# A change to a kernel

A Trainium2 kernel in raw Bass. Each change is traced through the code before it is run; then its result is given, and at the end why.

## The inputs

From the reference program:

~~~python
D_MODEL = 1024
BATCH = 1
SEQ = 1024
DEPTH = 1
D_MIX = D_MODEL
M_HEADS = 4
M_DH = 96
M_W = M_HEADS * M_DH
M_CHUNK = 64
M_CONV = 4
A_HEADS = 6
A_KV = 2
A_DH = 64
A_W = A_HEADS * A_DH
A_KVW = A_KV * A_DH
WINDOW = 128
S_HEADS = 4
S_DH = 64
S_W = S_HEADS * S_DH
S_BLOCK = 128
EPS = 1e-6
SPLITS = (M_W, M_W, M_HEADS, M_HEADS, M_W,
          A_W, A_KVW, A_KVW, A_W,
          S_W, S_W, S_W, S_W)
N_IN = int(sum(SPLITS))
OFFSETS = tuple(int(o) for o in np.cumsum(SPLITS)[:-1])
N_META = 16
D_CONV = D_MODEL
CONV_WIDTH = 31
N_HEADS = 8
HEAD_DIM = 128
N_KV_HEADS = 2
N_IDX_HEADS = 8
IDX_DIM = 64
TOPK_MAX = 256
D_FF = 2816
FFN_CONV_WIDTH = 3
ROPE_THETA = 10000.0
Q_BLOCK = 128
META_BONUS = 1e30
COLS = (
    2 * D_CONV,
    N_HEADS * HEAD_DIM,
    N_KV_HEADS * HEAD_DIM,
    N_KV_HEADS * HEAD_DIM,
    N_IDX_HEADS * IDX_DIM,
    IDX_DIM,
    N_IDX_HEADS,
    2 * D_MODEL,
)
D_IN_PROJ = sum(COLS)
_drawn_inputs = setup_inputs
def setup_inputs(seed=0):
    out = dict(first_inputs(seed))
    for name, value in second_inputs(seed + 1).items():
        if name != "x":
            out[name + "_2"] = value
    return out
def setup_inputs(seed=0):
    import zlib
    import numpy as np
    out = dict(_drawn_inputs(seed))
    spreads = {}
    factors = {'g_post': 2.927,
     'm_conv_b': 6.033,
     'm_b_i': 64.0,
     'm_norm_g': 4.487,
     'm_skip': 6.975,
     'a_sinks': 41.068,
     'conv_ln_g_2': 2.883,
     'conv_ln_b_2': 23.974,
     'conv_dw_b_2': 8.0,
     'ffn_dw_b_2': 8.0}
    for name, (base, spread) in spreads.items():
        noise = np.random.default_rng([zlib.crc32(name.encode()), seed]).standard_normal(out[name].shape)
        drawn = base * np.exp(spread * noise) if base else spread * noise
        out[name] = __import__('jax').numpy.asarray(drawn.astype(out[name].dtype))
    for name, factor in factors.items():
        out[name] = (out[name] * factor).astype(out[name].dtype)
    return out
~~~

## The kernel

This version passes the check below. Parts that the changes do not touch are left out, as marked.

~~~python
from contextlib import ExitStack
import concourse.bass as bass
import numpy as np
from concourse import mybir
ALU = mybir.AluOpType
ACT = mybir.ActivationFunctionType
AX = mybir.AxisListType
F32 = mybir.dt.float32
I32 = mybir.dt.int32
F32R = mybir.dt.float32r
P = 128
D = 1024
KT = D // P
T = 1024
TT = T // P
EPS = 1e-6
NEG = -1e30
MH, MD, MW = 4, 96, 384
AH, AKV, AD, AW = 6, 2, 64, 384
SH_, SD, SW = 4, 64, 256
OFF = dict(mu=0, mv=384, mi=768, mf=772, mz=776, aq=1160, ak=1544, av=1672, az=1800,
           sq=2184, sk=2440, sv=2696, sz=2952)
META = 16
L = T + META
LP = 1044
# ... lines 26 to 59 left out
def build(nc, a, out):
    ctx = ExitStack()
    held = []
    def at(name, offset, *shape, parts=P, dtype=F32):
        return nc.alloc_sbuf_tensor_at(name, [parts, *shape], dtype, offset=SBUF_BASE + 4 * offset)
    def sem(name, software_dma=False):
        handle = nc.alloc_semaphore(name=name)
        if not software_dma:
            held.append(handle)
        return handle
# ... lines 70 to 78 left out
    def high_part(dst, src):
        return nc.vector.tensor_copy(dst, src)
    def low_part(parts, slot, whole):
        high, low = parts
        return nc.gpsimd.tensor_tensor(low[:, slot], whole, high[:, slot].bitcast(F32), ALU.subtract)
# ... lines 84 to 87 left out
    with ctx:
        ctx.enter_context(nc.allow_non_contiguous_dma(reason="a few per-channel columns"))
        ps = ctx.enter_context(nc.psum_tensor("ps", [P, 8, 512], F32))
# ... lines 91 to 237 left out
        with nc.Block() as block:
            @block.sync
            def _(sp):
                w = a["w_in"][0].rearrange("(k p) n -> p k n", p=P)
                for c, (pieces, _) in enumerate(chunks):
                    if c >= 2:
                        sp.wait_ge(chunk_used, c - 1)
                    first = 0
# ... lines 246 to 254 left out
            def _(pe):
                landed = [0, 0]
                last = -1
                for u, (c, kind, first, width) in enumerate(units):
                    if c != last:
                        landed[c % 2] += 16 * len(chunks[c][0])
                        pe.wait_ge(w_in_r[c % 2], landed[c % 2])
                        last = c
# ... lines 263 to 280 left out
            def _(act):
                act.wait_ge(pad_ready, 2)
                for u, (c, kind, first, width) in enumerate(units):
# ... lines 284 to 290 left out
                    if kind in ("mi", "mf"):
                        dst, bias = (li, bi_col) if kind == "mi" else (fr, bf_col)
                        ins = nc.scalar.activation(dst[:, :].rearrange("p (s t) -> p s t", s=2), pair[0:MH],
# ... lines 294 to 299 left out
                    elif kind in ("aq", "sq", "sk"):
                        dst = dict(aq=aq, sq=sq, sk=sk)[kind][:, first // P, :].rearrange("p (s t) -> p s t", s=2)
                        ins = nc.scalar.mul(dst, pair, SD ** -0.5 if kind == "sk" else 1.0)
                    elif kind == "mv":
                        for i in range(2):
                            ins = nc.scalar.copy(v_aug[:, first + i, :, 0:MD],
                                                 pair[:, i, 0:width].rearrange("p (h d) -> p h d", d=MD))
                    elif kind == "avsv":
                        ins = nc.scalar.copy(avsv[:, first:first + 2, :], pair[:, :, 0:width])
                    else:
                        at0 = dict(mz=0, az=MW, sz=MW + AW)[kind]
                        ins = nc.scalar.activation(g_all[:, first:first + 2, at0:at0 + width], pair[:, :, 0:width], ACT.Silu)
                    ins.then_inc(unit_free[u % 4], 1)
# ... lines 313 to 326 left out
            def _(dve):
                n = Count()
                dve.wait_ge(pad_ready, 2)
                for h in range(MH):
                    dve.wait_ge(mu_ready, h + 1)
                    for j in range(4):
                        if j == 0:
                            ins = nc.vector.tensor_scalar(cu[:, h, :], mu[:, h, 0:T], cw[:, 0, h:h + 1], cb[:, h:h + 1],
                                                          ALU.mult, ALU.add)
                        else:
                            ins = nc.vector.scalar_tensor_tensor(cu[:, h, :], mu[:, h, j:j + T], cw[:, j, h:h + 1],
                                                                 cu[:, h, :], ALU.mult, ALU.add)
                        ins.then_inc(b_vec, 1)
# ... lines 340 to 373 left out
        with nc.Block() as block:
# ... lines 375 to 381 left out
            def _(act):
# ... lines 383 to 398 left out
                for h in range(MH):
                    for s, t0, w in segs:
# ... lines 401 to 405 left out
                        if d:
                            ins = nc.scalar.activation(e[:, 0:P], neg_md[:, s, :], ACT.Exp, bias=a_col[:, s, h:h + 1])
                        if w > d:
                            ins = nc.scalar.activation(e[:, d:w], neg_m[:, t0 + d:t0 + w], ACT.Exp,
                                                       bias=a_col[:, s, h:h + 1])
                        ins.then_inc(e_ready, 1)
# ... lines 412 to 415 left out
            def _(pe):
# ... lines 417 to 429 left out
                for r, row in enumerate((a_row, em_row)):
                    for i in range(TT):
                        tr = nc.tensor.transpose(ps[:, 7, 4 * (8 * r + i):4 * (8 * r + i) + 4],
                                                 row[:, P * i:P * (i + 1)], ident[0:MH, 0:MH])
# ... lines 434 to 467 left out
            def _(dve):
# ... lines 469 to 484 left out
                for h in range(MH):
# ... lines 486 to 502 left out
                    if h == 0:
                        for j in range(MH):
                            ins = nc.vector.tensor_scalar(cu[:, j, :], cu[:, j, :], skip_col[:, j:j + 1], None, ALU.mult)
                        ins.then_inc(scu_ready, 1)
# ... lines 507 to 550 left out
        with nc.Block() as block:
# ... lines 552 to 595 left out
            def copy_probs(engine, m, o0, o1):
                b0 = key_blocks(m)[0]
                src = ps[:, 4:7, :].rearrange("p b (o c q) -> p (b o) c q", c=2, q=P)
                dst = pT[:, m % 2].rearrange("p (o c) q -> p o c q", c=2)
                engine(dst[:, o0:o1, b0:, :], src[:, o0:o1, b0:, :]).then_inc(swa_pT, 1)
            @block.scalar
            def _(act):
                for n in range(NB):
# ... lines 604 to 606 left out
                    for h in range(AH):
                        ins = nc.scalar.activation(sc[:, n % 2, h, P * b0:], sc[:, n % 2, h, P * b0:], ACT.Exp,
                                                   bias=nmax[:, n % 2, h:h + 1], accum_out=esum[:, n % 2, h:h + 1])
                    ins.then_inc(swa_exp, 1)
# ... lines 611 to 613 left out
                    copy_probs(nc.scalar.copy, n, 0, 2)
            @block.vector
            def _(dve):
# ... lines 617 to 621 left out
                for n in range(NB + 1):
                    if n < NB:
# ... lines 624 to 627 left out
                        for e in range(2):
                            src = ps[:, 2 * e:2 * e + 2, :].rearrange("p b (c k) -> p (b c) k", k=2 * P)
                            ins = nc.vector.scalar_tensor_tensor(sc[:, n % 2, 3 * e:3 * e + 3, P * b0:],
                                                                 src[:, 0:3, P * b0:], AD ** -0.5,
                                                                 alibi[:, 3 * e:3 * e + 3, P * b0:], ALU.mult, ALU.add)
                        ins.then_inc(swa_bias, 1)
# ... lines 634 to 663 left out
        st_z, st_ln, st_vec, st_log, st_exp, st_tr, st_copied, st_pv, st_out, e_act = (
            sem(f"st_{n}") for n in ("z", "ln", "vec", "log", "exp", "tr", "copied", "pv", "out", "act"))
        NU = TT * SH_
        with nc.Block() as block:
# ... lines 668 to 705 left out
            def _(act):
# ... lines 707 to 711 left out
                def copy(u):
                    w = scores(u)[1]
                    act.wait_ge(st_tr, u + 1)
                    if u >= 2:
                        act.wait_ge(st_pv, u - 1)
                    nc.scalar.copy(sb_T[:, u % 2].rearrange("p s q -> p (s q)")[:, 0:w],
                                   ps[:, 4:6, :].rearrange("p b k -> p (b k)")[:, 0:w]).then_inc(st_copied, 1)
                nc.scalar.preload_act_table_set("natural_log_exp_and_others")
                for u in range(NU + 2):
# ... lines 721 to 733 left out
                    if u >= 2:
                        copy(u - 2)
# ... lines 736 to 770 left out
        yT_full, yT_free, o_full, o_ss, o_rt, f_vec, o_free = (sem(f"o_{n}") for n in ("tr", "trfree", "full", "ss", "rt", "vec", "free"))
        with nc.Block() as block:
# ... lines 773 to 804 left out
            def _(pool):
                for k in range(KT):
                    pool.wait_ge(w_high, k + 1)
                    low_part(w_parts, k, w_out[:, k, :]).then_inc(w_low, 1)
            @block.scalar
            def _(act):
                for k in range(KT):
                    act.wait_ge(wout_in[2 * k // KT], 16)
                    nc.scalar.copy(w_parts[0][:, k, :], w_out[:, k, :]).then_inc(w_high, 1)
# ... lines 814 to 824 left out
            def _(dve):
                for i in range(TT):
                    for g in range(2):
# ... lines 828 to 830 left out
                        src = ps[:, 4 + 2 * (i % 2) + g, :].rearrange("p (k t) -> p k t", k=4)
                        high, low = (part[:, i, 4 * g:4 * g + 4, :] for part in y_parts)
                        high_part(high, src).then_inc(y_high, 1)
                        dve.wait_ge(y_high, 2 * i + g + 1)
                        nc.vector.tensor_tensor(low, src, high.bitcast(F32), ALU.subtract).then_inc(yT_free, 1)
# ... lines 836 to 853 left out
        h2 = at("h2_high", 1536, KT, LP, dtype=F32R), at("h2_low", 33368, KT, LP, dtype=F32R)
        stream_dram = nc.dram_tensor("stream_spill", (P, TT + 1, D), F32, kind="Internal").ap()
        conv_cols = at("conv_cols", 9888, KT, 34)
        ffn_cols = at("ffn_cols", 1328, 44, 4)
        def norm_to_T(tag, gain, columns, split, rows_at, chan_at):
            g_rows = at(f"{tag}_gain", rows_at, D)
            hb = at(f"{tag}_h", rows_at + D, 2, D)
            scrap = at(f"{tag}_scrap", rows_at + 3 * D, D)
            nss, nrt, nrs = (at(f"{tag}_{n}", rows_at + 4 * D + 16 * i, 16) for i, n in enumerate(("ss", "rt", "rs")))
            chan = at(f"{tag}_chan", chan_at, columns[0], parts=columns[1])
            spilled = sem(f"{tag}_spilled")
            n_high = sem(f"{tag}_high")
            g_in, chan_in, n_ss, n_rt, n_vec, n_h, n_full, n_free = (
                sem(f"{tag}_{n}_s") for n in ("g_in", "chan", "ss", "rt", "vec", "h", "full", "free"))
# ... lines 868 to 873 stand in the diff
                    sp.dma_start(g_rows[:, :], a[gain].to_broadcast([P, D])).then_inc(g_in, 16)
                    for first, name, k in columns[2]:
                        sp.dma_start(chan[first:first + k, :], a[name][0] if k > 1 else a[name]).then_inc(chan_in, 16)
                    sp.dma_start(stream_dram[:, 0:TT], stream[:, 0:TT, :]).then_inc(spilled, 16)
                    sp.dma_start(stream_dram[0:META, TT], stream[0:META, TT, :]).then_inc(spilled, 16)
                    sp.wait_ge(spilled, 32)
                @block.scalar
                def _(act):
                    act.wait_ge(ss_zero, 1)
                    for i in range(NT):
                        if i:
                            act.wait_ge(n_ss, i)
                        nc.scalar.activation(scrap[0:rows[i], :], stream[0:rows[i], i, :], ACT.Square,
# ... lines 887 to 901 stand in the diff
                    nc.vector.memset(nss[:, :], 1.0).then_inc(ss_zero, 1)
                    dve.wait_ge(n_rt, 1)
                    nc.vector.reciprocal(nrs[:, 0:NT], nrt[:, 0:NT]).then_inc(n_vec, 1)
                    dve.wait_ge(n_vec, c.up())
                    dve.wait_ge(g_in, 16)
                    for i in range(NT):
                        r = rows[i]
                        if i >= 2:
                            dve.wait_ge(n_full, 2 * (i - 1))
# ... lines 911 to 914 left out
                    split_tile(NT - 1)
                    columns[3](dve, cols_done)
                @block.tensor
                def _(pe):
                    for i in range(NT):
                        r = rows[i]
                        pe.wait_ge(n_h, i + 1)
                        for g in range(2):
# ... lines 923 to 927 left out
                            tr.then_inc(n_full, 1)
# ... lines 929 to 934 left out
                def _(pool):
                    for part in split:
                        nc.gpsimd.tensor_scalar(part[:, :, L:LP], ones[:, 0:KT * (LP - L)].rearrange("p (k t) -> p k t", k=KT), 0.0, None, ALU.mult)
        def copy_conv_cols(dve, done):
            dve.wait_ge(done, 1)
            nc.vector.tensor_copy(conv_cols[:, :, :].rearrange("p k n -> p (k n)"), ps[:, 4, 0:KT * 34])
        def copy_ffn_cols(dve, done):
            dve.wait_ge(done, 1)
# ... lines 943 to 945 left out
        TAPS = 31
        sig_u = at("sig_u", 14336, 2, LP)
        hc = at("gated_u", 16424, KT, LP + TAPS - 1)
        cT = at("conv_T", 25016, KT, LP)
        mixT = at("gate_a_T", 43984, KT, LP)
        u_ring = at("u_ring", 41720, 2, KT, P)
        u_parts = at("u_high", 10240, 2, KT, P, dtype=F32R), at("u_low", 12288, 2, KT, P, dtype=F32R)
        GATE_A = 2 * D + 8 * P + 2 * 256 + 512 + 64 + 8
        def segs3(x):
            return x.rearrange("p (s t) -> p s t", t=SEG)
        def split_rows(bank, weights, slot, moving, full):
            for k in range(KT):
                for n, (wt, x) in enumerate(split_products(weights, moving)):
                    for s in range(3):
# ... lines 960 to 967 stand in the diff
        with nc.Block() as block:
            @block.sync
            def _(sp):
                for n in range(3 * KT):
                    first = P * (n // 3) + (D, 0, GATE_A)[n % 3]
                    if n >= 2:
                        sp.wait_ge(u_split[n % 2], n // 2)
                    sp.dma_start(u_ring[:, n % 2], w2[:, :, first:first + P]).then_inc(u_in[n % 2], 16)
            @block.tensor
            def _(pe):
                with pe.Fori(0, KT // 2) as i:
                    for m in range(6):
                        slot = m % 2
                        reader, full = ((gated, ug_full), (ga_ready, ua_full), (sig_ready, ga_full))[m % 3]
                        pe.wait_ge(u_split[slot], 3 * i + m // 2 + 1)
                        pe.wait_ge(reader, 2 * i + m // 3 + (2 if m % 3 == 2 else 1))
                        split_rows(3 * slot, u_parts, slot, h2, full)
            @block.scalar
            def _(act):
                mf = mixT[:, :, :].rearrange("p k t -> p (k t)")
                act.sem_inc(sig_ready, 1)
                act.sem_inc(ga_ready, 1)
                def high(i, m):
                    if m >= 6:
                        i, m = i + 1, m - 6
                    act.wait_ge(u_in[m % 2], 16 * (3 * i + m // 2 + 1))
                    nc.scalar.copy(u_parts[0][:, m % 2], u_ring[:, m % 2]).then_inc(u_high_done[m % 2], 1)
                def tile(i, slot, last):
                    j = 2 * i + slot
                    banks = ps[:, 3 * slot:3 * slot + 3, 0:SEG]
# ... lines 998 to 1003 stand in the diff
                        high(i, 3 * slot + 3)
                    act.wait_ge(ga_full, j + 1)
                    if not last:
                        high(i, 3 * slot + 4)
# ... lines 1008 to 1031 stand in the diff
                        j = 2 * i + slot
                        dve.wait_ge(sig_ready, j + 2)
                        dve.wait_ge(ua_full, j + 1)
# ... lines 1035 to 1055 stand in the diff
        i_parts = at("pw_high", 10240, 2, KT, P, dtype=F32R), at("pw_low", 12288, 2, KT, P, dtype=F32R)
        c_parts = at("conv_high", 16424, KT, LP, dtype=F32R), at("conv_low", 25016, KT, LP, dtype=F32R)
        mix_dram = nc.dram_tensor("mix_spill", (P, KT, LP), F32, kind="Internal").ap()
        i_in = sems("i_in", 2)
        i_high_done, i_split, c_high_done, c_split = (sem(f"i_{n}") for n in ("high", "split", "c_high", "c_split"))
        spill = sem("spill")
        sum_full, sq_full, sq_used, mean_ready, centred, sq_ready, std_ready, rstd_ready, ln_ready, act_ready, pw_full, mix_ready = (
            sem(f"i_{n}") for n in ("sum", "sqfull", "squsd", "mean", "centred", "sq", "std", "rstd", "ln", "act", "pw", "mix"))
        with nc.Block() as block:
            @block.sync
            def _(sp):
                wp = a["conv_pw_out_2"][0].rearrange("(k p) n -> p k n", p=P)
                for j in range(KT):
                    if j == 0:
                        sp.wait_ge(sq_used, KT)
# ... lines 1071 to 1079 stand in the diff
                    pool.wait_ge(i_high_done, j + 1)
                    low_part(i_parts, j % 2, i_ring[:, j % 2]).then_inc(i_split, 1)
                low_weights(0)
                for k in range(KT):
                    pool.wait_ge(c_high_done, k + 1)
                    low_part(c_parts, k, cT[:, k, :]).then_inc(c_split, 1)
                for j in range(1, KT):
                    low_weights(j)
            @block.tensor
            def _(pe):
                for k in range(KT):
                    for s in range(3):
                        mm = nc.tensor.matmul(ps[:, s, 0:SEG], ones, cT[:, k, SEG * s:SEG * (s + 1)],
# ... lines 1093 to 1100 left out
                for j in range(KT):
# ... lines 1102 to 1104 left out
                    elif j == 1:
                        pe.wait_ge(std_ready, 1)
                    else:
                        pe.wait_ge(mix_ready, j - 1)
# ... lines 1109 to 1117 left out
            def _(act):
                for k in range(KT):
                    act.wait_ge(centred, k + 1)
                    if k >= 2:
                        act.wait_ge(sq_used, k - 1)
                    nc.scalar.activation(ln_sq[:, k % 2, :], cT[:, k, :], ACT.Square).then_inc(sq_ready, 1)
                act.wait_ge(sq_used, KT)
                nc.scalar.activation(segs3(ln_mean[:, :]), ps[:, 3:6, 0:SEG], ACT.Sqrt, scale=1.0 / D,
                                     bias=eps_col).then_inc(std_ready, 1)
                for k in range(KT):
# ... lines 1128 to 1133 stand in the diff
                    dve.wait_ge(i_in[j % 2], 16 * (j // 2 + 1))
                    high_part(i_parts[0][:, j % 2], i_ring[:, j % 2]).then_inc(i_high_done, 1)
                def high_channels(k):
                    dve.wait_ge(act_ready, k + 1)
                    high_part(c_parts[0][:, k, :], cT[:, k, :]).then_inc(c_high_done, 1)
                dve.wait_ge(sum_full, 1)
                nc.vector.tensor_scalar(segs3(ln_mean[:, :]), ps[:, 0:3, 0:SEG], 1.0 / D, None, ALU.mult).then_inc(mean_ready, 1)
                dve.wait_ge(mean_ready, 1)
                for k in range(KT):
                    nc.vector.tensor_tensor(cT[:, k, :], cT[:, k, :], ln_mean[:, :], ALU.subtract).then_inc(centred, 1)
# ... lines 1144 to 1147 left out
                for k in range(KT):
                    nc.vector.tensor_tensor(cT[:, k, :], cT[:, k, :], ln_rstd[:, :], ALU.mult).then_inc(ln_ready, 1)
# ... lines 1150 to 1154 left out
                for j in range(KT):
# ... lines 1156 to 1158 left out
                    nc.vector.tensor_tensor(segs3(mixT[:, j, :]), segs3(mixT[:, j, :]), ps[:, 3 * (j % 2):3 * (j % 2) + 3, 0:SEG],
                                            ALU.mult).then_inc(mix_ready, 1)
# ... lines 1161 to 1163 left out
        rot = at("rotated", 9888, NR, LP)
        p_ring = at("p_ring", 25552, 2, KT, P)
        p_parts = at("p_high", 27600, 2, KT, P, dtype=F32R), at("p_low", 29648, 2, KT, P, dtype=F32R)
        swapped = at("swapped", 31696, LP)
        wi_w = at("index_weight_cols", 32744, KT, NI)
        wi_parts = (at("index_weight_high", 32808, 1, KT, NI, dtype=F32R), at("index_weight_low", 32872, 1, KT, NI, dtype=F32R))
        raw = at("raw_heads", 41720, 2, LP)
        rope = at("rope_tables", 43808, 4, LP)
# ... lines 1172 to 1177 left out
        p_full, raw_ready, swap_full, swap_used, p_vec, rot_ready, wi_full, cos_done = (
            sem(f"p_{n}") for n in ("full", "raw", "swap", "swap_used", "vec", "rot", "wi", "cos"))
        with nc.Block() as block:
            @block.sync
            def _(sp):
# ... lines 1183 to 1186 left out
                with sp.Fori(1, K0 // 2 + 1) as i:
                    for slot in range(2):
                        columns = w2[:, :, ds(P * (2 * i + slot) + C_Q, P)]
# ... lines 1190 to 1199 left out
            def _(pe):
                def project(j, slot, swaps):
                    pe.wait_ge(p_split, j + 1)
                    if not isinstance(j, int) or j >= 2:
# ... lines 1204 to 1207 left out
                def swap(j, slot, perm):
                    pe.wait_ge(raw_ready, j + 1)
                    for s in range(3):
                        n = 3 * j + s
                        if not isinstance(n, int) or n >= 2:
# ... lines 1213 to 1217 left out
                with pe.Fori(1, QI0 // 2) as i:
# ... lines 1219 to 1232 left out
            def _(pool):
                with pool.Fori(0, KI0 // 2) as i:
                    for slot in range(2):
                        pool.wait_ge(p_high_done, 2 * i + slot + 1)
                        low_part(p_parts, slot, p_ring[:, slot]).then_inc(p_split, 1)
                pool.wait_ge(wi_high_done, 1)
                low_part(wi_parts, 0, wi_w[:, :, :]).then_inc(wi_split, 1)
                pool.wait_ge(p_high_done, NR)
                low_part(p_parts, 0, p_ring[:, 0]).then_inc(p_split, 1)
            @block.scalar
            def _(act):
                def high(j, slot, landed):
                    act.wait_ge(p_in[slot], landed)
                    nc.scalar.copy(p_parts[0][:, slot], p_ring[:, slot]).then_inc(p_high_done, 1)
                def copy_raw(j, slot):
                    act.wait_ge(p_full, j + 1)
                    if not isinstance(j, int) or j + 2 < KI0:
                        high(j + 2, slot, 8 * (j - slot) + 32)
                    elif j + 2 == KI0:
                        high(KI0, 0, 16 * (KI0 // 2) + 32)
                    if not isinstance(j, int) or j >= 2:
                        act.wait_ge(rot_ready, j - 1)
                    nc.scalar.copy(segs3(raw[:, slot, :]), ps[:, 3 * slot:3 * slot + 3, 0:SEG]).then_inc(raw_ready, 1)
                high(0, 0, 16)
                high(1, 1, 16)
                copy_raw(0, 0)
                copy_raw(1, 1)
                with act.Fori(1, QI0 // 2) as i:
# ... lines 1261 to 1263 left out
                nc.scalar.copy(wi_parts[0][:, 0], wi_w[:, :, :]).then_inc(wi_high_done, 1)
# ... lines 1265 to 1269 left out
            def _(dve):
                rf = rot[:, :, :].rearrange("p j t -> p (j t)")
                def rotate(j, slot, table):
                    y = rf[:, ds(LP * j, LP)]
# ... lines 1274 to 1284 left out
                with dve.Fori(0, QI0 // 2) as i:
# ... lines 1286 to 1306 left out
        gate_out = [at("gate_b_out0", 31696, LP), at("gate_b_out1", 51768, LP)]
        gateb_dram = nc.dram_tensor("gate_b_spill", (KT, P, LP), F32, kind="Internal").ap()
# ... lines 1309 to 1320 left out
        vw_in, dots_full, relu_ready, acc_done, k_vec, v_full, gb_full, v_free, gb_free = (
            sem(f"k_{n}") for n in ("vw", "dots", "relu", "acc", "vec", "v_full", "gb_full", "v_free", "gb_free"))
        with nc.Block() as block:
# ... lines 1324 to 1333 left out
            def _(pe):
# ... lines 1335 to 1349 left out
                for i in range(TT + 1):
                    r, first = (P, META + P * i) if i < TT else (META, 0)
                    if i:
                        pe.wait_ge(v_free, i)
                    for k in range(KT):
                        for n, (h, wt) in enumerate(split_products(h2, v_parts)):
                            mm = nc.tensor.matmul(ps[0:r, 7, 0:2 * P], h[:, k, first:first + r], wt[:, 0, k, :],
# ... lines 1357 to 1365 left out
            def _(pool):
                pool.wait_ge(v_high_done, 1)
                low_part(v_parts, 0, v_w[:, :, :]).then_inc(v_split, 1)
                for j in range(KT):
                    pool.wait_ge(g_high_done, j + 1)
                    low_part(g_parts, j % 2, g_ring[:, j % 2]).then_inc(g_split, 1)
            @block.scalar
            def _(act):
                def high(j):
                    act.wait_ge(k_in[j % 2], 16 * (j // 2 + 1))
                    nc.scalar.copy(g_parts[0][:, j % 2], g_ring[:, j % 2]).then_inc(g_high_done, 1)
                act.wait_ge(vw_in, 16)
                nc.scalar.copy(v_parts[0][:, 0], v_w[:, :, :]).then_inc(v_high_done, 1)
# ... lines 1379 to 1388 left out
                for i in range(TT + 1):
                    r = P if i < TT else META
                    act.wait_ge(v_full, i + 1)
                    nc.scalar.copy(v[0:r, i, :], ps[0:r, 7, 0:2 * P]).then_inc(v_free, 1)
                high(0)
                high(1)
                for j in range(KT):
                    act.wait_ge(gb_full, j + 1)
                    if j + 2 < KT:
                        high(j + 2)
# ... lines 1399 to 1407 left out
            def _(dve):
# ... lines 1409 to 1412 left out
                for i in range(1, TT):
                    w = P * (i + 1)
                    for h in range(NI):
                        dve.wait_ge(relu_ready, u + 1)
                        if h == 0:
                            ins = nc.vector.tensor_scalar(score(i), relu[:, u % 2, 0:w], wi[:, i, h:h + 1], None, ALU.mult)
                        else:
                            dve.wait_ge(acc_done, u)
                            ins = nc.vector.scalar_tensor_tensor(score(i), relu[:, u % 2, 0:w], wi[:, i, h:h + 1],
                                                                 score(i), ALU.mult, ALU.add)
                        ins.then_inc(acc_done, 1)
# ... lines 1424 to 1462 left out
                with dve.Fori(0, 31) as b:
# ... lines 1464 to 1487 left out
        prob = at("probs", 1536, 3, LP - 4)
# ... lines 1489 to 1496 left out
        l_qk, l_sc, l_max_s, l_exp, l_prob, l_tr, l_copy, l_pv, l_out, l_vec, m_s = (
            sem(f"l_{n}") for n in ("qk", "sc", "max", "exp", "prob", "tr", "copy", "pv", "out", "vec", "meta"))
        m_vec, m_exp = sem("m_vec"), sem("m_exp")
        with nc.Block() as block:
# ... lines 1501 to 1551 left out
            def _(act):
                for u in range(NU + 3):
# ... lines 1554 to 1559 left out
                    if 2 <= u < NU + 2:
# ... lines 1561 to 1565 left out
                        nc.scalar.copy(prT[0:META, m % 2, 0, :], ps[0:META, 3, 0:P])
                        nc.scalar.copy(prT[:, m % 2, 1:i + 2, :], ps[:, 3:6, :].rearrange("p b (c q) -> p (b c) q", q=P)[:, 1:i + 2, :])\
                            .then_inc(l_copy, 1)
                    if u >= 3:
# ... lines 1570 to 1572 left out
                        nc.scalar.copy(rot[:, h, META + P * i:META + P * (i + 1)], ps[:, 6, 0:P]).then_inc(l_out, 1)
# ... lines 1574 to 1576 left out
            def _(dve):
                k = Count()
                for u in range(NU + 1):
                    if u < NU:
# ... lines 1581 to 1587 left out
                        row = bias[:, first_of[i]:first_of[i] + P * (i + 1)] if i else causal
                        nc.vector.tensor_scalar(p[:, 0:META], lg[:, 0:META], SCALE, None, ALU.mult)
                        nc.vector.scalar_tensor_tensor(p[:, META:w], lg[:, META:w], SCALE, row, ALU.mult, ALU.add).then_inc(l_sc, 1)
# ... lines 1591 to 1626 left out
        mixT = at("mix_T", 34944, KT, LP)
# ... lines 1628 to 1631 left out
        gb_in, mix_in, wm_in, m_full, m_free, m_done, strm_in, mo_high, mo_split, at_high, at_split = (
            sem(f"mo_{n}") for n in ("gb", "mix", "wm", "full", "free", "done", "strm", "high", "split", "at_high", "at_split"))
        with nc.Block() as block:
            @block.sync
            def _(sp):
                wo = a["attn_w_o_2"][0].rearrange("(k p) n -> p k n", p=P)
                for j in range(KT):
# ... lines 1639 to 1641 left out
                    if j == 1:
                        sp.dma_start(gateb[:, :, :], gateb_dram.rearrange("k p t -> p k t")).then_inc(gb_in, 16)
                        sp.dma_start(mixT[:, :, :], mix_dram).then_inc(mix_in, 16)
# ... lines 1645 to 1661 left out
            def _(act):
                def high(j):
                    act.wait_ge(mo_in[j % 2], 16 * (j // 2 + 1))
                    nc.scalar.copy(o_parts[0][:, j % 2], o_ring[:, j % 2]).then_inc(mo_high, 1)
# ... lines 1666 to 1671 left out
            def _(pool):
                pool.wait_ge(mo_high, 1)
                low_part(o_parts, 0, o_ring[:, 0]).then_inc(mo_split, 1)
                for k in range(0, KT, 2):
                    pool.wait_ge(at_high, k + 1)
                    low_part(att_parts, k, attT[:, k, :]).then_inc(at_split, 1)
                for j in range(1, KT):
                    pool.wait_ge(mo_high, j + 1)
                    low_part(o_parts, j % 2, o_ring[:, j % 2]).then_inc(mo_split, 1)
            @block.vector
            def _(dve):
                for k in range(KT):
                    high_part(att_parts[0][:, k, :], attT[:, k, :]).then_inc(at_high, 1)
# ... lines 1685 to 1691 left out
                for j in range(KT):
# ... lines 1693 to 1696 left out
                    nc.vector.tensor_tensor(mixT[:, j, :], mixT[:, j, :], gateb[:, j, :], ALU.add).then_inc(m_done, 1)
        wm_parts = at("w_merge_high", 9888, KT, D, dtype=F32R), at("w_merge_low", 1536, KT, D, dtype=F32R)
        mix_parts = at("mix_high", 26592, KT, LP, dtype=F32R), at("mix_low", 34944, KT, LP, dtype=F32R)
        r_full, r_free, r_high, r_split, r_low = (sem(f"r_{n}") for n in ("full", "free", "high", "split", "low"))
        with nc.Block() as block:
# ... lines 1702 to 1706 left out
            def _(pe):
                for i in range(TT + 1):
                    r, first = (P, META + P * i) if i < TT else (META, 0)
# ... lines 1710 to 1730 left out
            def _(dve):
# ... lines 1732 to 1737 left out
                for i in range(TT + 1):
                    r = P if i < TT else META
                    dve.wait_ge(r_full, i + 1)
                    row = stream[0:r, i, :].rearrange("p (b n) -> p b n", b=2)
# ... lines 1742 to 1746 left out
        FT = 22
        TAP = 3
# ... lines 1749 to 1756 left out
        with nc.Block() as block:
# ... lines 1758 to 1807 left out
            def _(dve):
                af = actT[:, :, :].rearrange("p k t -> p (k t)")
                cf = ffn_cols[:, :, :].rearrange("p k n -> p (k n)")
# ... lines 1811 to 1813 left out
                def tile(j, slot, last):
                    y_b = af[:, ds(LP * j, LP)]
                    for half, y in ((0, f_a[:, :]), (1, y_b)):
                        dve.wait_ge(f_raw_done[half], j + 2)
                        if not last:
                            dve.wait_ge(f_full[half], j + 1)
                            cut(j + 1, half)
                        if half == 0:
                            dve.wait_ge(f_done, j + 1)
                        for t in range(TAP):
                            x_t = f_raw[:, slot, half, t:t + LP]
                            w_t = cf[:, ds(4 * j + 4 * FT * half + t, 1)]
                            if t == 0:
                                ins = nc.vector.tensor_scalar(y, x_t, w_t, cf[:, ds(4 * j + 4 * FT * half + TAP, 1)], ALU.mult, ALU.add)
                            else:
                                ins = nc.vector.scalar_tensor_tensor(y, x_t, w_t, y, ALU.mult, ALU.add)
                            if half == 0 and t == TAP - 1:
                                ins.then_inc(fa_conv, 1)
                            else:
                                ins.then_inc(f_vec2, 1)
                                dve.wait_ge(f_vec2, 5 * j + (t + 1 if half == 0 else t + 3))
                    dve.wait_ge(f_silu, j + 1)
                    nc.vector.tensor_tensor(y_b, y_b, f_a[:, :], ALU.mult).then_inc(f_done, 1)
# ... lines 1837 to 1846 left out
        GROUPS = [(0, 6), (6, 6), (12, 5), (17, 5)]
        GK = 6
        NG = len(GROUPS)
# ... lines 1850 to 1864 left out
        with nc.Block() as block:
            @block.sync
            def _(sp):
                w = a["ffn_down_2"][0].rearrange("(k p) n -> p k n", p=P)
                for q in range(NQD):
                    first, n = GROUPS[q % NG]
# ... lines 1871 to 1901 left out
            def _(pool):
# ... lines 1903 to 1908 left out
                for t in range(TT * NQD):
                    q, i = t // TT, t % TT
                    first, n = GROUPS[q % NG]
# ... lines 1912 to 1917 left out
            def _(dve):
# ... lines 1919 to 1928 left out
                for t in range(TT * NQD):
                    q, i = t // TT, t % TT
                    first, n = GROUPS[q % NG]
# ... lines 1932 to 1976 left out
~~~

## The check

Each version is built for the chip and then run in the instruction-level simulator with its race detector on. The run must end, and the outputs must be finite and agree with the reference within bounds. A version can fail by a data race, a semaphore race, a deadlock, NaN or inf, wrong values, a read of memory that it has not written, or a refusal by the build. The simulator fills memory that was never written with NaN and refuses most reads of bytes that still belong to an earlier tile.

## Change 1, to the kernel above

~~~diff
--- before.py
+++ after.py
@@ -868,6 +868,10 @@
             ss_zero, cols_done = sem(f"{tag}_z"), sem(f"{tag}_cols")
             NT = TT + 1
             rows = [P] * TT + [META]
+            def half_tile(i, g):
+                first = META + P * i if i < TT else 0
+                return (ps[:, 2 * (i % 2) + g, :].rearrange("p (k t) -> p k t", k=4)[:, :, 0:rows[i]],
+                        *(x[:, 4 * g:4 * g + 4, first:first + rows[i]] for x in split))
             with nc.Block() as block:
                 @block.sync
                 def _(sp):
@@ -887,15 +891,16 @@
                                              accum_out=nss[0:rows[i], i:i + 1]).then_inc(n_ss, 1)
                     act.wait_ge(n_ss, NT)
                     nc.scalar.activation(nrt[:, 0:NT], nss[:, 0:NT], ACT.Sqrt, scale=1.0 / D, bias=eps_col).then_inc(n_rt, 1)
+                    for i in range(NT):
+                        for g in range(2):
+                            act.wait_ge(n_full, 2 * i + g + 1)
+                            src, high, low = half_tile(i, g)
+                            nc.scalar.copy(high, src).then_inc(n_high, 1)
                 @block.vector
                 def _(dve):
                     def split_tile(i):
-                        first = META + P * i if i < TT else 0
                         for g in range(2):
-                            dve.wait_ge(n_full, 2 * i + g + 1)
-                            src = ps[:, 2 * (i % 2) + g, :].rearrange("p (k t) -> p k t", k=4)[:, :, 0:rows[i]]
-                            high, low = (x[:, 4 * g:4 * g + 4, first:first + rows[i]] for x in split)
-                            high_part(high, src).then_inc(n_high, 1)
+                            src, high, low = half_tile(i, g)
                             dve.wait_ge(n_high, 2 * i + g + 1)
                             nc.vector.tensor_tensor(low, src, high.bitcast(F32), ALU.subtract).then_inc(n_free, 1)
                     c = Count()
@@ -960,8 +965,10 @@
                         mm = nc.tensor.matmul(ps[:, bank + s, 0:SEG], wt[:, slot, k, :], x[:, k, SEG * s:SEG * (s + 1)],
                                               start=(k == 0 and n == 0), stop=(k == KT - 1 and n == 2))
             mm.then_inc(full, 1)
+        pool_taps = sem("u_pool_taps")
+        DVE_TOKENS = 840
         u_in, u_high_done, u_split = sems("u_in", 2), sems("u_high", 2), sems("u_split", 2)
-        ug_full, sig_ready, ua_full, gated, h_vec, hc_pad, ga_full, ga_ready = (
+        ug_full, sig_ready, ua_full, gated, dve_taps, hc_pad, ga_full, ga_ready = (
             sem(f"u_{n}") for n in ("g_full", "sig", "a_full", "gated", "vec", "pad", "ga_full", "ga_ready"))
         w2 = a["w_in_2"][0].rearrange("(k p) n -> p k n", p=P)
         ds = bass.ds
@@ -998,6 +1005,8 @@
                     act.wait_ge(ug_full, j + 1)
                     high(i, 3 * slot + 2)
                     act.wait_ge(gated, j + 1)
+                    if not isinstance(i, int) or i:
+                        act.wait_ge(pool_taps, (TAPS + 1) * (j - 1))
                     nc.scalar.activation(segs3(sig_u[:, slot, :]), banks, ACT.Sigmoid).then_inc(sig_ready, 1)
                     act.wait_ge(ua_full, j + 1)
                     if not last:
@@ -1008,24 +1017,55 @@
                     nc.scalar.activation(segs3(mf[:, ds(LP * j, LP)]), banks, ACT.Sigmoid).then_inc(ga_ready, 1)
                 high(0, 0)
                 high(0, 1)
-                with act.Fori(0, KT // 2 - 1) as i:
+                tile(0, 0, False)
+                tile(0, 1, False)
+                with act.Fori(1, KT // 2 - 1) as i:
                     for slot in range(2):
                         tile(i, slot, False)
                 tile(KT // 2 - 1, 0, False)
                 tile(KT // 2 - 1, 1, True)
+            row = LP + TAPS - 1
+            hcf, cf = hc[:, :, :].rearrange("p k t -> p (k t)"), cT[:, :, :].rearrange("p k t -> p (k t)")
+            colf = conv_cols[:, :, :].rearrange("p k n -> p (k n)")
+            def tap(vec, j, slot, t, first, last):
+                sums = cf[:, ds(LP * j + first, last - first)], sig_u[:, slot, first:last]
+                if t == TAPS:
+                    return vec.tensor_tensor(sums[0], sums[0], sums[1], ALU.add)
+                x_t, w_t = hcf[:, ds(row * j + (t + first), last - first)], colf[:, ds(34 * j + t, 1)]
+                if t == 0:
+                    return vec.tensor_scalar(sums[0], x_t, w_t, colf[:, ds(34 * j + TAPS, 1)], ALU.mult, ALU.add)
+                if t == 1:
+                    return vec.tensor_scalar(sums[1], x_t, w_t, None, ALU.mult)
+                return vec.scalar_tensor_tensor(sums[t % 2], x_t, w_t, sums[t % 2], ALU.mult, ALU.add)
+            def taps(engine, vec, done, j, slot, which, first, last):
+                for t in which:
+                    if t >= 2:
+                        engine.wait_ge(done, (TAPS + 1) * j + (t if t == TAPS else t - 1))
+                    tap(vec, j, slot, t, first, last).then_inc(done, 1)
             @block.gpsimd
             def _(pool):
                 nc.gpsimd.memset(hc[:, :, 0:TAPS - 1], 0.0).then_inc(hc_pad, 1)
-                with pool.Fori(0, KT // 2) as i:
-                    for m in range(6):
-                        pool.wait_ge(u_high_done[m % 2], 3 * i + m // 2 + 1)
-                        low_part(u_parts, m % 2, u_ring[:, m % 2]).then_inc(u_split[m % 2], 1)
+                def low(i, m):
+                    if m >= 6:
+                        i, m = i + 1, m - 6
+                    pool.wait_ge(u_high_done[m % 2], 3 * i + m // 2 + 1)
+                    low_part(u_parts, m % 2, u_ring[:, m % 2]).then_inc(u_split[m % 2], 1)
+                def tile(i, slot, last):
+                    j = 2 * i + slot
+                    cuts = (0, TAPS // 3, 2 * TAPS // 3, TAPS + 1)
+                    for third in range(3):
+                        if not last:
+                            low(i, 3 * slot + 3 + third)
+                        if third == 0:
+                            pool.wait_ge(gated, j + 2)
+                        taps(pool, nc.gpsimd, pool_taps, j, slot, range(cuts[third], cuts[third + 1]), DVE_TOKENS, LP)
+                for m in range(3):
+                    low(0, m)
+                for j in range(KT):
+                    tile(j // 2, j % 2, j == KT - 1)
             @block.vector
             def _(dve):
                 dve.wait_ge(hc_pad, 1)
-                row = LP + TAPS - 1
-                hcf, cf = hc[:, :, :].rearrange("p k t -> p (k t)"), cT[:, :, :].rearrange("p k t -> p (k t)")
-                colf = conv_cols[:, :, :].rearrange("p k n -> p (k n)")
                 dve.sem_inc(gated, 1)
                 with dve.Fori(0, KT // 2) as i:
                     for slot in range(2):
@@ -1035,21 +1075,7 @@
                         nc.vector.tensor_tensor(segs3(hcf[:, ds(row * j + TAPS - 1, LP)]), segs3(sig_u[:, slot, :]),
                                                 ps[:, 3 - 3 * slot:6 - 3 * slot, 0:SEG], ALU.mult).then_inc(gated, 1)
                         dve.wait_ge(gated, j + 2)
-                        sums = cf[:, ds(LP * j, LP)], sig_u[:, slot, :]
-                        for t in range(TAPS):
-                            y = sums[t % 2]
-                            x_t = hcf[:, ds(row * j + t, LP)]
-                            w_t = colf[:, ds(34 * j + t, 1)]
-                            if t == 0:
-                                ins = nc.vector.tensor_scalar(y, x_t, w_t, colf[:, ds(34 * j + TAPS, 1)], ALU.mult, ALU.add)
-                            elif t == 1:
-                                ins = nc.vector.tensor_scalar(y, x_t, w_t, None, ALU.mult)
-                            else:
-                                dve.wait_ge(h_vec, (TAPS + 1) * j + t - 1)
-                                ins = nc.vector.scalar_tensor_tensor(y, x_t, w_t, y, ALU.mult, ALU.add)
-                            ins.then_inc(h_vec, 1)
-                        dve.wait_ge(h_vec, (TAPS + 1) * j + TAPS)
-                        nc.vector.tensor_tensor(sums[0], sums[0], sums[1], ALU.add).then_inc(h_vec, 1)
+                        taps(dve, nc.vector, dve_taps, j, slot, range(TAPS + 1), 0, DVE_TOKENS)
         ln_mean, ln_rstd = at("ln_mean", 41720, LP), at("ln_rstd", 42768, LP)
         ln_sq = at("ln_sq", 14336, 2, LP)
         i_ring = at("i_ring", 14336, 2, KT, P)
@@ -1071,9 +1097,6 @@
                     if j >= 2:
                         sp.wait_ge(i_split, j - 1)
                     sp.dma_start(i_ring[:, j % 2], wp[:, :, P * j:P * (j + 1)]).then_inc(i_in[j % 2], 16)
-                sp.wait_ge(mix_ready, KT)
-                sp.dma_start(mix_dram, mixT[:, :, :]).then_inc(spill, 16)
-                sp.wait_ge(spill, 16)
             @block.gpsimd
             def _(pool):
                 def low_weights(j):
@@ -1128,6 +1151,10 @@
                     act.wait_ge(ln_ready, k + 1)
                     nc.scalar.activation(cT[:, k, :], cT[:, k, :], ACT.Silu, scale=conv_cols[:, k, 32:33],
                                          bias=conv_cols[:, k, 33:34]).then_inc(act_ready, 1)
+                for j in range(KT):
+                    act.wait_ge(mix_ready, j + 1)
+                    act.dma_start(mix_dram[:, j, :], mixT[:, j, :]).then_inc(spill, 16)
+                act.wait_ge(spill, 16 * KT)
             @block.vector
             def _(dve):
                 def high_weights(j):
~~~

### Trace

1. The diff, hunk by hunk.
 a. `half_tile(i, g)` in `norm_to_T`: names the PSUM half (bank `2*(i%2)+g`) and the matching columns of the two `split` tensors.
 b. The high copy moves from the DVE queue to a new ACT loop. ACT waits `n_full` and increments `n_high`; DVE waits `n_high`, subtracts and increments `n_free`.
 c. `pool_taps` is a new semaphore, `DVE_TOKENS = 840`, and `h_vec` becomes `dve_taps`.
 d. The ACT tile gains a wait on `pool_taps` before the sigmoid into `sig_u`.
 e. ACT peels tiles 0 and 1, and the Fori starts at 1. The conv taps become shared helpers; GpSimd takes tokens 840 to 1044, with its low parts interleaved. Buffers are `hc`, `cT`, `sig_u` and `conv_cols`.
 f. The DVE taps shrink to tokens 0 to 840.
 g. SP loses the one `mix_dram` spill; ACT issues eight, one per `j`, on `spill`.

2. Norm, high copy. Does a bank get two engines at once? At i=0, g=0, ACT waits `n_full` >= 1, copies bank 0 and gives `n_high`=1; DVE waits `n_high` >= 1 and subtracts from bank 0. Meanwhile ACT goes to bank 1. ACT returns to bank 0 at i=2, on `n_full` >= 5. The PE must have rewritten bank 0 for that, and its reuse wait lies in left-out lines 923 to 927. `n_free` still comes from the subtraction, which now follows the ACT copy, so a wait on it covers both readers. The last half is i=8, g=1: `n_high` >= 18, bank 1, columns 0:16.

3. DVE no longer waits `n_full` directly. `n_high` >= 2i+g+1 comes only from ACT copies issued in order, each behind its own `n_full` wait, so the PE write is still ordered before the subtraction. The `n_high` increments have one source.

4. Can ACT be stuck here? Its loop follows `n_rt`, which DVE needs before any normalised row. `n_full`=1 needs `n_h`=1, which needs `n_rt` and nothing later from ACT. No cycle in the printed lines. ScalarE reading PSUM and writing a 4-byte SBUF tensor is legal, and `u_parts[0]` is already written by `nc.scalar.copy`. The Pool zeroing touches only L:LP = 1040:1044, while the copies end at 16+1024 = 1040.

5. Low parts on Pool. Before the tiles, m = 0, 1, 2. Tile j=0 does m=3, 4, 5; j=1 does 6, 7, 8, that is i=1, m=0, 1, 2; j=7 does none. The total is 3+7*3 = 24, equal to 4*6. The wait for m=7 is `u_high_done[1]` >= 3*1+0+1 = 4; high parts m=1, 3, 5, 7 on that slot make it the fourth. The counts agree.

6. Does interleaving deadlock? Tile 0: low 3 needs high 3, which ACT issues after `ua_full` >= 1, and the PE needs low 1 for that. Pool then waits `gated` >= 2, which needs `sig_ready` >= 2 and `ua_full` >= 1, both reached. Low 4 needs high 4, after `ga_full` 1: PE m=2 needs low 2 and `sig_ready` 2. Low 5 needs high 5, issued in ACT tile 1 after `ug_full` 2: PE m=3 needs low 3 and `gated` 2. All available.
 Tile 1: low 6 needs `ua_full` 2 (low 4, `ga_ready` 2), low 7 needs `ga_full` 2 (low 5, `sig_ready` 3), low 8 needs `ug_full` 3 (low 6, `gated` 3). High 8 stands before ACT's new wait in tile 2.

7. The new ACT wait generally: tile j waits `pool_taps` >= 32(j-1), the finish of Pool tile j-2. The latest low part inside that Pool tile is number 3(j-2)+5 = 3j-1, whose high part is the first one of ACT tile j-1. That is earlier on ACT, so no cycle. At j=7 the wait is 192 and Pool tile 5 ends at 192. The wait is skipped at j=0, 1 because `tile(0, ...)` passes integer 0; slots are fresh there.

8. `sig_u` sharing. The sigmoid for j overwrites slot j%2, last used by tile j-2. Pool's final add is its 32nd increment, so 32(j-1) covers it. For DVE, `gated` >= j+1 means the multiply of j-1 finished; it stands behind the final add of j-2 on VectorE, which the Trainium skill (PSUM page) calls a strict FIFO queue. The multiply for j reads the whole slot before Pool or DVE writes partial sums: both wait `gated` >= j+2, where the count began with `dve.sem_inc(gated, 1)`. For j=0 that is 2.

9. Overlap between Pool and DVE in the taps. DVE writes columns 0:840 of `cf` row j and of `sig_u`; Pool writes 840:1044. Pool reads `hcf` from row*j+840+t, up to t=30: 870 to 1074, and row = 1074. DVE reads up to 870. Both only read `hc`, whose row j is complete after `gated`. DVE writes later rows only. The pads 0:30 come from Pool's memset, which DVE waits for.

10. Chain waits on Pool: t=2 waits 32j+1, so t=0 is done; t=3 waits 32j+2, so t=1 is done; t=31 waits 32j+31, so all sums are done. The cuts are (0, 10, 20, 32), so `range(20, 32)` contains the final add. One engine increments `pool_taps`. Could t=1's increment stand in for t=0's? ScalarE, VectorE and GpSimdE queues are strict FIFO, and these are elementwise ops on each core's own partitions, so the GPSIMD cross-core warning does not bite.

11. Operands: all are fp32 SBUF tensors, none in PSUM, so GpSimd may touch them. `conv_cols` is written in an earlier block by `copy_conv_cols`. Does GpSimd take `scalar_tensor_tensor` with a [P,1] scalar? The Trainium skill does not say; `nc.gpsimd.tensor_scalar` and `tensor_tensor` are used in the printed code. This remains a residual risk. Pool indices are Python integers, and column 31 of each 34 is the bias, as before.

12. `mixT` spill. ACT waits `mix_ready` >= j+1, then sends row j; the row has its final value after that multiply. Eight increments of 16 give 128, and the only wait is 16*8, the full total, so no mixed partial count can satisfy it early. DVE needs nothing from ACT after the SiLUs, so the loop cannot block. DMA issue from ACT is legal HWDGE. The load of `mix_dram` comes in a later block, after ACT's wait. The overwriting of `mixT` by `raw` and `rope` is likewise beyond this block's end. SP's removed waits guarded only that spill.

13. One extra semaphore: the allocation total sits in left-out lines and cannot be formed.

14. Weighing: no fault follows from the printed lines. The riskiest new access is ACT's sigmoid into `sig_u[:, slot]` while Pool might still sum there, closed by `act.wait_ge(pool_taps, (TAPS + 1) * (j - 1))`. The remaining doubt is a build refusal of the GpSimd op, or of one more semaphore. The forecast is a pass.

Verdict before the run: it passes the check (chance of passing: 79 in 100).

### Result

The version was refused by the build.

~~~text
ValueError: I-5614: Engine Pool is invalid for TensorScalarPtr instruction. Must be DVE. A scalar_tensor_tensor runs only on the Vector engine (DVE), and the compiler refuses the program. Use nc.vector.scalar_tensor_tensor
  line 1065, in _: tile(j // 2, j % 2, j == KT - 1)
  line 1061, in tile: taps(pool, nc.gpsimd, pool_taps, j, slot, range(cuts[third], cuts[third + 1]), DVE_TOKENS, LP)
  line 1044, in taps: tap(vec, j, slot, t, first, last).then_inc(done, 1)
  line 1039, in tap: return vec.scalar_tensor_tensor(sums[t % 2], x_t, w_t, sums[t % 2], ALU.mult, ALU.add)
~~~

## Trying a fix

The message says that a scalar_tensor_tensor runs only on VectorE. Its innermost frame, line 1039, is the last return of `tap`, reached from line 1061, where the change passes `nc.gpsimd`. Step 11 left this open as a risk. Taps 0 and 1 return earlier as `tensor_scalar` and tap 31 is a `tensor_tensor`; taps 2 to 30 all take the refused form. The repair must multiply and add separately on GpSimd, with scratch for 1044 - 840 = 204 words. `u_ring` ends at 41720 + 2048 = 43768 and `mixT` starts at 43984, so 216 words lie between. Each product and add needs its own wait, giving 2 + 29*2 + 1 = 61 increments a tile, so the ScalarE wait must count 61 too. VectorE keeps its form.

~~~diff
--- before.py
+++ after.py
@@ -968,4 +968,6 @@
         pool_taps = sem("u_pool_taps")
         DVE_TOKENS = 840
+        POOL_STEPS = 2 * TAPS - 1
+        product = at("u_pool_product", 43768, LP - DVE_TOKENS)
         u_in, u_high_done, u_split = sems("u_in", 2), sems("u_high", 2), sems("u_split", 2)
         ug_full, sig_ready, ua_full, gated, dve_taps, hc_pad, ga_full, ga_ready = (
@@ -1007,5 +1009,5 @@
                     act.wait_ge(gated, j + 1)
                     if not isinstance(i, int) or i:
-                        act.wait_ge(pool_taps, (TAPS + 1) * (j - 1))
+                        act.wait_ge(pool_taps, POOL_STEPS * (j - 1))
                     nc.scalar.activation(segs3(sig_u[:, slot, :]), banks, ACT.Sigmoid).then_inc(sig_ready, 1)
                     act.wait_ge(ua_full, j + 1)
@@ -1046,4 +1048,16 @@
             def _(pool):
                 nc.gpsimd.memset(hc[:, :, 0:TAPS - 1], 0.0).then_inc(hc_pad, 1)
+                def split_taps(j, slot, which):
+                    for t in which:
+                        if t >= 2:
+                            pool.wait_ge(pool_taps, POOL_STEPS * j + 2 * t - 2)
+                        if t < 2 or t == TAPS:
+                            tap(nc.gpsimd, j, slot, t, DVE_TOKENS, LP).then_inc(pool_taps, 1)
+                        else:
+                            sums = cf[:, ds(LP * j + DVE_TOKENS, LP - DVE_TOKENS)], sig_u[:, slot, DVE_TOKENS:LP]
+                            x_t = hcf[:, ds(row * j + (t + DVE_TOKENS), LP - DVE_TOKENS)]
+                            nc.gpsimd.tensor_scalar(product[:, :], x_t, colf[:, ds(34 * j + t, 1)], None, ALU.mult).then_inc(pool_taps, 1)
+                            pool.wait_ge(pool_taps, POOL_STEPS * j + 2 * t - 1)
+                            nc.gpsimd.tensor_tensor(sums[t % 2], sums[t % 2], product[:, :], ALU.add).then_inc(pool_taps, 1)
                 def low(i, m):
                     if m >= 6:
@@ -1059,5 +1073,5 @@
                         if third == 0:
                             pool.wait_ge(gated, j + 2)
-                        taps(pool, nc.gpsimd, pool_taps, j, slot, range(cuts[third], cuts[third + 1]), DVE_TOKENS, LP)
+                        split_taps(j, slot, range(cuts[third], cuts[third + 1]))
                 for m in range(3):
                     low(0, m)
~~~

GpSimd now issues only `tensor_scalar` and `tensor_tensor`, and taps 0 and 1 were built before the refusal. Tap t waits for 61j + 2t - 2 and its add for one more, so the shared product is neither read early nor overwritten early. Tile j ends at 61(j + 1), which the ScalarE wait matches. No semaphore is added. The risks are a left-out tensor in the 204 words of scratch, or another fault of the change that the refusal hid; both look unlikely. Chance of passing: 80 in 100.

The patched version passed the check.

The pass confirms that GpSimd accepts the split multiply and add, and that the scratch at 43768 disturbed nothing the check sees. It was not run on a chip. The patch cures the fault for the check. It adds order: one `product` makes each multiply wait for the add before it, across both sums. The forecast's "GpSimd now issues only `tensor_scalar` and `tensor_tensor`" is false: `nc.gpsimd.memset` on `hc` stays.

## Why change 1 failed

The deciding rule comes from the message: this instruction has one legal engine, and the build enforces that before any order or value is examined. Before the change every tap was issued in the vector block, where the form is legal, and GpSimd only zeroed the pads and made low parts. No timing or semaphore value is involved.

On a chip. The build refuses this version, so no program exists and nothing reaches a chip.

The trace in hindsight. Step 11 reached the right place and asked "Does GpSimd take `scalar_tensor_tensor` with a [P,1] scalar?". It then left the answer as "a residual risk", and step 14 ranked that doubt below a pass at 79.

The printed code leaned one way. Every `scalar_tensor_tensor` in the printed lines of the kernel before the change is called on `nc.vector`. The printed Pool instructions are of other kinds, such as `nc.gpsimd.tensor_tensor` in `low_part` and `nc.gpsimd.tensor_scalar` in the padding. The change therefore brought a new pair of engine and instruction, needed from the third tap of the first tile. That called for a far lower chance, although the code alone does not prove a refusal.

The counts of steps 5, 7 and 9 hold: 24 low parts, the wait of 4 for m = 7, the limit 192 at j = 7 and the columns up to 1074. In the patched version that limit becomes 61 * 6 = 366, because a Pool tile now gives 61 increments. Step 3 says too much with "DVE no longer waits `n_full` directly": only `split_tile` lost that wait, and the row loop keeps `dve.wait_ge(n_full, 2 * (i - 1))`. Its argument about the subtraction does not depend on this. Step 12 is wrong on one overlap: `raw` starts at 41720 and takes 2 * 1044 words, so it ends at 43808, below `mixT` at 43984. Of the two tensors it names, only `rope`, from 43808 to 47984, overwrites part of `mixT`, and that does not change the step's conclusion.

To carry over. When a change passes another engine into a shared helper, list each instruction the helper emits and look for that instruction already used on that engine. In particular, `scalar_tensor_tensor` is refused on Pool, and a multiply by `tensor_scalar` followed by a `tensor_tensor` add was accepted there.
